# A change to a kernel

A Trainium2 kernel in Tile. Each change is traced through the code before it is run; then its result is given, and at the end why.

## The inputs

From the reference program:

~~~python
D_MODEL = 1024
BATCH = 1
SEQ = 512
DEPTH = 2
SSD_EXPAND = 2
SSD_INNER = SSD_EXPAND * D_MODEL
SSD_HEAD_DIM = 64
SSD_HEADS = SSD_INNER // SSD_HEAD_DIM
SSD_GROUPS = 4
SSD_STATE = 128
SSD_CONV = 5
SSD_CHUNK = 128
SSD_CONV_CH = SSD_INNER + 2 * SSD_GROUPS * SSD_STATE
DIFF_HEAD_DIM = 64
DIFF_HEADS = D_MODEL // (2 * DIFF_HEAD_DIM)
DIFF_WIDTH = DIFF_HEADS * 2 * DIFF_HEAD_DIM
Q_BLOCK = 128
ROPE_THETA = 10000.0
MEM_TOKENS = 256
CROSS_HEADS = 4
CROSS_HEAD_DIM = D_MODEL // CROSS_HEADS
CROSS_WIDTH = CROSS_HEADS * CROSS_HEAD_DIM
N_BRANCH = 3
IN_COLS = (SSD_INNER + SSD_CONV_CH + 2 * SSD_HEADS + 4 * DIFF_WIDTH
           + 2 * CROSS_WIDTH + N_BRANCH * D_MODEL)
DEEPNORM_ALPHA = (2 * DEPTH) ** 0.25
DEEPNORM_BETA = (8 * DEPTH) ** -0.25
NORM_EPS = 1e-5
kernel_name = 'hybrid_ssd_diffattn_memxattn_deepnorm'
~~~

The reference program's inputs, by name, type and shape:

~~~text
x: float32 [1, 512, 1024]
mem: float32 [1, 256, 1024]
positions: int32 [1, 512]
w_in: float32 [2, 1024, 14400]
conv_w: float32 [2, 5, 3072]
conv_b: float32 [2, 3072]
dt_bias: float32 [2, 2, 32]
a_log: float32 [2, 2, 32]
d_skip: float32 [2, 32]
ssd_norm_w: float32 [2, 2048]
diff_lam: float32 [2, 4, 64]
diff_norm_w: float32 [2, 128]
w_mem_kv: float32 [2, 1024, 2048]
w_br_ssd: float32 [2, 2048, 1024]
w_br_diff: float32 [2, 1024, 1024]
w_br_cross: float32 [2, 1024, 1024]
gate_b: float32 [2, 3, 1024]
w_out: float32 [2, 1024, 1024]
ln_g: float32 [2, 1024]
ln_b: float32 [2, 1024]
~~~

## The kernel

This version passes the check below. Parts that the changes do not touch are left out, as marked.

~~~python
import math
from contextlib import ExitStack
import numpy as np
import concourse.bass as bass
import concourse.bacc as bacc
import concourse.tile as tile
from concourse import mybir
from concourse.bass_utils import run_bass_kernel_spmd
F32 = mybir.dt.float32
F32R = mybir.dt.float32r
I32 = mybir.dt.int32
AF = mybir.ActivationFunctionType
ALU = mybir.AluOpType
AX = mybir.AxisListType
PSUM = bass.MemoryType.PSUM
DRAM = bass.MemoryType.DRAM
P = 128
S = 512
D = 1024
KC = D // P
NL = 2
M = 256
EPS = 1e-5
ALPHA = (2 * NL) ** 0.25
NH = 32
UZ, UXS, UB, UC, UQ, UK, UV, UDG, UCQ, UCG, UGL = 0, 16, 32, 36, 40, 48, 56, 64, 72, 80, 88
UMK, UMV, UBS, UBD, UBC, UO, NU = 112, 120, 128, 144, 152, 160, 168
PCW, PCB, PNW, PGB, PDN, PLG, PLB, PDS, NP_ = 0, 120, 144, 160, 184, 185, 193, 201, 217
CID, CTF, CTB, CON, CMK, CINV, CSG, NCST = 0, 128, 256, 384, 512, 768, 769, 770
AHEAD = {(0, 1): [(2, 0)], (0, 2): [(2, 1)], (0, 3): [(2, 2)], (1, 1): [(2, 3)], (1, 3): [(2, 4)],
         (2, 1): [(1, 0)], (2, 3): [(1, 1)], (3, 1): [(1, 2)], (3, 3): [(1, 3)]}
def bc(ap, shape):
    return ap.broadcast_to(shape)
class Net:
    def __init__(self, ctx, tc, a, out):
        self.tc, self.nc, self.a, self.out = tc, tc.nc, a, out
        self.plan = []
        E = ctx.enter_context
        pool = tc.tile_pool
        self.cp = E(pool(name="cp", bufs=1))
        self.wp = E(pool(name="wp", bufs=2))
        self.xp = E(pool(name="xp", bufs=1))
        self.dp = E(pool(name="dp", bufs=2, space=DRAM))
        self.pj = E(pool(name="pj", bufs=3, space=PSUM))
        self.pm = E(pool(name="pm", bufs=3, space=PSUM))
        self.pt = E(pool(name="pt", bufs=2, space=PSUM))
        self.n = 0
    def t(self, pool, shape, tag, dt=F32, bufs=None):
        self.n += 1
        kw = {} if bufs is None else {"bufs": bufs}
        return pool.tile(shape, dt, tag=tag, name=f"{tag}_{self.n}", **kw)
    def bank(self, pool, tag):
        return self.t(pool, [P, 512], tag)
    def tt(self, out, a, b, op, eng=None):
        (eng or self.nc.vector).tensor_tensor(out=out, in0=a, in1=b, op=op)
    def stt(self, out, a, s, b, op0, op1):
        self.nc.vector.scalar_tensor_tensor(out=out, in0=a, scalar=s, in1=b, op0=op0, op1=op1)
    def ts(self, out, a, s1, op0, s2=None, op1=None, eng=None):
        kw = {} if op1 is None else {"op1": op1}
        (eng or self.nc.vector).tensor_scalar(out=out, in0=a, scalar1=s1, scalar2=s2, op0=op0, **kw)
    def act(self, out, a, f=AF.Copy, **kw):
        self.nc.scalar.activation(out=out, in_=a, func=f, **kw)
    def split(self, h, l, x):
        self.act(h, x)
        self.tt(l, x, h, ALU.subtract)
    def mm(self, out, a, b, first=True, last=True):
        self.nc.tensor.matmul(out=out, lhsT=a, rhs=b, start=first, stop=last)
    def mm3(self, out, ah, al, bh, bl, first, last):
        self.mm(out, al, bh, first, False)
        self.mm(out, ah, bl, False, False)
        self.mm(out, ah, bh, False, last)
    def tr(self, out, x):
        self.nc.tensor.transpose(out=out, in_=x, identity=self.ident)
    def rsqrt(self, pool, x, n):
        y = self.t(pool, [P, n], "rs_y")
        u = self.t(pool, [P, n], "rs_u")
        q = self.t(pool, [P, n], "rs_q")
        self.ts(q.bitcast(I32), x.bitcast(I32), 1, ALU.logical_shift_right)
        self.ts(y.bitcast(I32), q.bitcast(I32), -1.0, ALU.mult, float(0x5F3759DF), ALU.add)
        self.ts(u, x, -0.5, ALU.mult)
        for _ in range(3):
            self.tt(q, y, y, ALU.mult)
            self.tt(q, q, u, ALU.mult)
            self.stt(y, q, 1.5, y, ALU.add, ALU.mult)
        return y
    def T(self, fn, unit=None):
        self.plan.append((unit, fn))
    def emit(self, look_raw=2, look=2):
        units = [u for u, _ in self.plan if u is not None]
        raws, done, k = {}, {}, 0
        def ahead(upto_raw, upto):
            for i in range(len(raws), min(upto_raw, len(units))):
                r = self.t(self.wp, [P, 1024], "wr", bufs=2)
                self.nc.sync.dma_start(out=r, in_=self.a["wu"][units[i][0], units[i][1]])
                raws[i] = r
            for i in range(len(done), min(upto, len(units))):
                h = self.t(self.wp, [P, 1024], "wh", F32R, bufs=3)
                l = self.t(self.wp, [P, 1024], "wl", F32R, bufs=3)
                self.split(h, l, raws[i])
                done[i] = (h, l)
        ahead(1, 1)
        self.setup()
        for u, fn in self.plan:
            ahead(k + look_raw + (u is not None), k + look + (u is not None))
            if u is None:
                fn()
            else:
                fn(*done[k])
                k += 1
    def proj(self, wh, wl, rh=None, rl=None, n=512):
        rh, rl = (self.xh, self.xl) if rh is None else (rh, rl)
        ps = self.bank(self.pj, "pj")
        for k in range(KC):
            c = slice(k * P, (k + 1) * P)
            self.mm3(ps[:, :n], wh[:, c], wl[:, c], rh[:, k, :], rl[:, k, :], k == 0, k == KC - 1)
        return ps[:, :n]
    def setup(self):
        nc, a = self.nc, self.a
        cst = self.t(self.cp, [P, NCST], "cst")
        self.ident = cst[:, CID:CID + P]
        self.tf = cst[:, CTF:CTF + P]
        self.tb = cst[:, CTB:CTB + P]
        self.ones = cst[:, CON:CON + P]
        self.msk = cst[:, CMK:CMK + 2 * P].rearrange("p (d q) -> p d q", d=2)
        self.xh = self.t(self.xp, [P, KC, S], "xh", F32R)
        self.xl = self.t(self.xp, [P, KC, S], "xl", F32R)
        with self.tc.tile_pool(name="s0", bufs=1, reuse_waits="tile") as sp:
            for k in range(KC):
                x0 = self.t(sp, [P, S], "x0", bufs=KC)
                nc.sync.dma_start(out=x0, in_=a["xT"][:, k, :])
                self.split(self.xh[:, k, :], self.xl[:, k, :], x0)
        nc.sync.dma_start(out=cst, in_=a["cst"])
        self.cst = cst
    def rope_tables(self, sp, tag):
        nc, cst = self.nc, self.cst
        MAGIC = 1.5 * 2.0 ** 23
        self.cos = self.t(self.cp, [P, S], "cos")
        self.sin = self.t(self.cp, [P, S], "sin")
        t0, t1 = (self.t(sp, [P, 4, S], tag) for _ in range(2))
        pi = t0[:, 0, :].bitcast(I32)
        nc.sync.dma_start(out=pi, in_=self.a["pos"].broadcast_to([P, S]))
        ang, m, m1 = (t0[:, i, :] for i in (1, 2, 3))
        r, k, tot = (t1[:, i, :] for i in (0, 1, 2))
        nc.vector.tensor_copy(out=ang, in_=pi)
        self.ts(ang, ang, cst[:, CINV:CINV + 1], ALU.mult)
        def bits(v, n):
            f, e = math.frexp(v)
            return math.ldexp(round(f * 2 ** n), e - n)
        tau = 2.0 * math.pi
        tau_lo = 2.4492935982947064e-16
        p1 = bits(tau, 12)
        p2 = bits(tau - p1, 12)
        p3 = tau - p1 - p2 + tau_lo
        def rnd(o, x, s):
            self.ts(o, x, s, ALU.mult, MAGIC, ALU.add)
            self.ts(o, o, MAGIC, ALU.subtract)
        def wrap(x):
            rnd(k, x, 1.0 / tau)
            for part in (p1, p2, p3):
                self.stt(x, k, -part, x, ALU.mult, ALU.add)
        rnd(m, ang, 1.0 / 4096.0)
        self.stt(tot, m, -4096.0, ang, ALU.mult, ALU.add)
        wrap(tot)
        rnd(m1, m, 1.0 / 1024.0)
        self.stt(m, m1, -1024.0, m, ALU.mult, ALU.add)
        for mult, e in ((m, 12), (m1, 22)):
            c = math.remainder(2.0 ** e, tau)
            c -= tau_lo * round((2.0 ** e - c) / tau)
            c1 = bits(c, 12)
            c2 = bits(c - c1, 12)
            c3 = c - c1 - c2
            self.ts(r, mult, c1, ALU.mult)
            wrap(r)
            for part in (c2, c3):
                self.stt(r, mult, part, r, ALU.mult, ALU.add)
            self.tt(tot, tot, r, ALU.add)
        wrap(tot)
        lim = 3.1415925
        self.ts(r, tot, 0.5, ALU.mult)
        self.ts(tot, tot, lim, ALU.min, -lim, ALU.max)
        self.act(self.sin, tot, AF.Sin)
        self.ts(self.sin, self.sin, cst[:, CSG:CSG + 1], ALU.mult)
        self.act(r, r, AF.Sin)
        self.tt(r, r, r, ALU.mult)
        self.ts(self.cos, r, -2.0, ALU.mult, 1.0, ALU.add)
    def layer_params(self, l):
        nc, a = self.nc, self.a
        pr = self.t(self.cp, [P, NP_], "pr", bufs=2)
        nc.sync.dma_start(out=pr, in_=a["pk"][l])
        self.par = pr
        self.hgb = self.t(self.cp, [P, 24], "hgb", bufs=2)
        self.ts(self.hgb, pr[:, PGB:PGB + 24], 0.5, ALU.mult)
        self.hcw = self.t(self.cp, [P, 144], "hcw", bufs=2)
        self.ts(self.hcw, pr[:, PCW:PCW + 144], 0.5, ALU.mult)
    def mem_kv(self, l):
        def load(mp):
            self.mp = mp
            self.mh = self.t(mp, [P, KC, M], "mh", F32R, bufs=1)
            self.ml = self.t(mp, [P, KC, M], "ml", F32R, bufs=1)
            for k in range(0, KC, 2):
                m0 = self.t(mp, [P, 2, M], "m0", bufs=1)
                self.nc.sync.dma_start(out=m0, in_=self.a["memT"][:, k:k + 2, :])
                self.split(self.mh[:, k:k + 2, :], self.ml[:, k:k + 2, :], m0)
            self.dk = [self.t(self.dp, [KC, P, 2, M], f"dkv{i}") for i in range(2)]
        def job(i, j):
            def f(wh, wl):
                x = self.proj(wh, wl, self.mh, self.ml, M)
                if i:
                    v = self.t(self.mp, [P, M], "mv", bufs=2)
                    self.act(v, x)
                    x = self.bank(self.pt, "pt")[:, :M]
                    for k in range(2):
                        self.tr(x[:, k * P:(k + 1) * P], v[:, k * P:(k + 1) * P])
                o = self.t(self.mp, [P, 2, M], "mo", F32R, bufs=2)
                self.split(o[:, 0, :], o[:, 1, :], x)
                self.nc.sync.dma_start(out=self.dk[i][j], in_=o.bitcast(F32))
            return f, (l, (UMV if i else UMK) + j)
        return load, job
    def dt_tables(self, l):
        nc, a, sp = self.nc, self.a, self.xp
        scr = self.t(self.sp, [P, 4 * S], "yh")
        scw = self.t(self.sp, [P, 4 * S], "yl", F32R)
        at = [0]
        def take(n, c=None):
            o = scr[:, at[0]:at[0] + n]
            at[0] += n
            return o if c is None else o.rearrange("p (c h) -> p c h", c=c)
        w = take(KC * 64, KC)
        nc.sync.dma_start(out=w, in_=a["wdt"][l])
        wh = scw[:, :KC * 64].rearrange("p (k h) -> p k h", k=KC)
        wl = scw[:, KC * 64:2 * KC * 64].rearrange("p (k h) -> p k h", k=KC)
        self.split(wh, wl, w)
        al = take(64)
        nc.sync.dma_start(out=al, in_=a["alog"][l:l + 1].broadcast_to([P, 64]))
        db = take(64)
        nc.sync.dma_start(out=db, in_=a["dtb"][l:l + 1].broadcast_to([P, 64]))
        self.act(al, al, AF.Exp)
        N = 256
        ps = self.bank(self.pj, "pj")
        for k in range(KC):
            self.mm3(ps[:64], wh[:, k, :], wl[:, k, :], self.xh[:, k, :], self.xl[:, k, :], k == 0, k == KC - 1)
        xc = self.t(self.sp, [64, S], "acc", bufs=2)
        self.act(xc, ps[:64])
# ... lines 244 to 247 left out
        x = take(256, 4)
        self.tt(x, pt[:, :N].rearrange("p (c h) -> p c h", c=4), bc(db[:, None, :], [P, 4, 64]), ALU.add)
        e = take(256, 4)
        z = take(256, 4)
# ... lines 252 to 264 left out
        da = take(256, 4)
        self.stt(da, dt, -1.0, bc(al[:, None, :], [P, 4, 64]), ALU.mult, ALU.mult)
        cum = self.cum = self.t(sp, [P, 4, 64], "cum")
        wst = self.wst = self.t(sp, [P, 4, 64], "wst")
        dtot = self.dtot = self.t(sp, [P, 4, 64], "dtot")
        pc = self.bank(self.pm, "pm")
# ... lines 271 to 274 left out
        for d in range(2):
            self.mm(pv[:, 2 + d], self.ones, da[:, :, d * 32:(d + 1) * 32])
            ds_ = slice(d * 32, (d + 1) * 32)
            self.tt(wst[:, :, ds_], pv[:, 2 + d], cum[:, :, ds_], ALU.subtract)
            self.act(dtot[:, :, ds_], pv[:, 2 + d], AF.Exp)
        self.act(wst, wst, AF.Exp)
        self.tt(wst, wst, dt, ALU.mult)
        bi = self.bias = self.t(sp, [P, 4, 64], "bias")
        self.ts(bi, dt, 1e-37, ALU.max)
# ... lines 284 to 292 left out
        self.deb = self.t(self.dp, [64, S], "deb")
        nc.sync.dma_start(out=self.dab, in_=cT[:, 0, :])
        nc.sync.dma_start(out=self.deb, in_=cT[:, 1, :])
    def conv(self, ps, ci, out):
        sp = self.sp
        acc = self.t(sp, [P, S], "acc", bufs=2)
        th = self.t(sp, [P, S], "th", bufs=2)
        cw = lambda j: self.hcw[:, ci * 5 + j:ci * 5 + j + 1]
        self.act(acc, ps, AF.Identity, scale=cw(2), bias=self.hcw[:, 120 + ci:121 + ci])
        for j in (-2, -1, 1, 2):
            o, i = slice(max(0, -j), S - max(0, j)), slice(max(0, j), S - max(0, -j))
            self.stt(acc[:, o], ps[:, i], cw(2 + j), acc[:, o], ALU.mult, ALU.add)
        self.act(th, acc, AF.Tanh)
        self.stt(out, th, 1.0, acc, ALU.add, ALU.mult)
    def ssd(self, l):
        nc = self.nc
        def begin():
            self.layer_params(l)
            self.br = self.t(self.xp, [P, KC, S], "mrg")
            self.sp_ctx = ExitStack()
            sp = self.sp = self.sp_ctx.enter_context(self.tc.tile_pool(name="ssdp", bufs=1, reuse_waits="tile"))
            self.sqa = self.t(sp, [P, S], "sqa")
            nc.gpsimd.memset(self.sqa, 0.0)
        def bpart(g):
            def f(wh, wl):
                self.bC = self.t(self.sp, [P, S], "bC")
                self.conv(self.proj(wh, wl), 16 + g, self.bC)
                pt = self.bank(self.pt, "pt")
                for c in range(4):
                    self.tr(pt[:, c * P:(c + 1) * P], self.bC[:, c * P:(c + 1) * P])
                self.bT = self.t(self.sp, [P, S], "bT")
                self.act(self.bT, pt)
            return f
        def cpart(g):
            def f(wh, wl):
                self.cC = self.t(self.sp, [P, S], "cC", bufs=2)
                self.conv(self.proj(wh, wl), 20 + g, self.cC)
                pg = self.bank(self.pm, "pm")
                for c in range(4):
                    q = slice(c * P, (c + 1) * P)
                    self.mm(pg[:, q], self.bC[:, q], self.cC[:, q])
                self.gs = self.t(self.sp, [P, 4, P], "gs", bufs=2)
                self.act(self.gs, pg.rearrange("p (c q) -> p c q", c=4))
                self.xsT = self.t(self.sp, [P, 4, S], "xsT", bufs=2)
                self.xsC = {}
            return f
        def xpart(g, b):
            def f(wh, wl):
                xc = self.xsC[b] = self.t(self.sp, [P, S], f"xsC{b}")
                self.conv(self.proj(wh, wl), 4 * g + b, xc)
                pt = self.bank(self.pt, "pt")
                for c in range(4):
                    self.tr(pt[:, c * P:(c + 1) * P], xc[:, c * P:(c + 1) * P])
                self.act(self.xsT[:, :, b * P:(b + 1) * P], pt.rearrange("p (c e) -> p c e", c=4))
            return f
        def states(g):
            def f():
                sp = self.sp
                self.prev = {}
                for d, order in ((0, (0, 1, 2)), (1, (3, 2, 1))):
                    hs = slice(d * 32 + g * 8, d * 32 + g * 8 + 8)
                    old = None
                    for c in order:
                        xw = self.t(sp, [P, 8, 64], "xw", bufs=2)
                        self.tt(xw, self.xsT[:, c, :].rearrange("p (h e) -> p h e", h=8),
                                bc(self.wst[:, c, hs, None], [P, 8, 64]), ALU.mult, nc.gpsimd)
                        ps = self.bank(self.pm, "pm")
                        self.mm(ps, self.bT[:, c * P:(c + 1) * P], xw)
                        pv = self.t(sp, [P, 8, 64], f"prev{d}{c}")
                        psv = ps.rearrange("p (h e) -> p h e", h=8)
                        if old is None:
                            self.act(pv, psv)
                        else:
                            self.tt(pv, old, bc(self.dtot[:, c, hs, None], [P, 8, 64]), ALU.mult)
                            self.tt(pv, pv, psv, ALU.add)
                        old = pv
                        self.prev[d, c + 1 if d == 0 else c - 1] = pv.rearrange("p h e -> p (h e)")
            return f
        def zpart(g, b):
            def f(wh, wl):
                ps = self.proj(wh, wl)
                th = self.t(self.sp, [P, S], "th", bufs=2)
                self.act(th, ps, AF.Tanh, scale=0.5)
                self.sz = self.t(self.sp, [P, S], "sz", bufs=2)
                self.stt(self.sz, th, 1.0, ps, ALU.add, ALU.mult)
            return f
        def ypart(g, b):
            def f():
                sp = self.sp
                if b == 0:
                    self.yh = self.t(sp, [P, 4, S], "yh", F32R)
                    self.yl = self.t(sp, [P, 4, S], "yl", F32R)
                eb = self.t(sp, [P, 2, S], "eb", bufs=2)
                for hh in range(2):
                    h = g * 8 + 2 * b + hh
                    src = self.deb.rearrange("(d h) q -> h d q", d=2)[h:h + 1]
                    nc.sync.dma_start(out=eb[hh * 64:(hh + 1) * 64], in_=src.broadcast_to([64, 2, S]))
                for d, cs in ((0, (1, 2, 3)), (1, (0, 1, 2))):
                    ps = self.bank(self.pm, "pm")
                    for c in cs:
                        q = slice(c * P, (c + 1) * P)
                        self.mm(ps[:, q], self.prev[d, c][:, b * P:(b + 1) * P], self.cC[:, q])
                    q = slice(cs[0] * P, (cs[2] + 1) * P)
                    self.tt(eb[:, d, q], ps[:, q], eb[:, d, q], ALU.mult)
                py = self.bank(self.pm, "pm")
                for hh in range(2):
                    h = g * 8 + 2 * b + hh
                    ab = self.t(sp, [P, 2, 4, P], "ab", bufs=2)
                    src = self.dab.rearrange("(d h) q -> h d q", d=2)[h:h + 1]
                    nc.sync.dma_start(out=ab.rearrange("p d c q -> p d (c q)"), in_=src.broadcast_to([P, 2, S]))
                    self.tt(ab, ab, bc(self.msk[:, :, None, :], [P, 2, 4, P]), ALU.min)
                    for d in range(2):
                        for c in range(4):
                            j = 32 * d + h
                            self.act(ab[:, d, c, :], ab[:, d, c, :], AF.Exp, bias=self.bias[:, c, j:j + 1])
                    self.tt(ab[:, 0], ab[:, 0], ab[:, 1], ALU.add)
                    m = self.t(sp, [P, 4, P], "m", bufs=2)
                    self.tt(m, ab[:, 0], self.gs, ALU.mult)
                    for c in range(4):
                        e = slice(b * P + hh * 64, b * P + hh * 64 + 64)
                        self.mm(py[hh * 64:(hh + 1) * 64, c * P:(c + 1) * P], self.xsT[:, c, e], m[:, c, :])
                y = self.t(sp, [P, S], "y", bufs=2)
                self.stt(y, self.xsC[b], self.par[:, PDS + 4 * g + b:PDS + 4 * g + b + 1], py, ALU.mult, ALU.add)
                self.tt(y[:, P:], y[:, P:], eb[:, 0, P:], ALU.add)
                self.tt(y[:, :3 * P], y[:, :3 * P], eb[:, 1, :3 * P], ALU.add)
                self.tt(y, y, self.sz, ALU.mult)
                nw = self.par[:, PNW + 4 * g + b:PNW + 4 * g + b + 1]
                self.act(self.yh[:, b, :], y, scale=nw)
                self.stt(self.yl[:, b, :], y, nw, self.yh[:, b, :], ALU.mult, ALU.subtract)
                sq = self.t(sp, [P, S], "sq", bufs=1)
                self.act(sq, y, AF.Square)
                self.tt(self.sqa, self.sqa, sq, ALU.add, nc.gpsimd)
            return f
        def wpart(g, u):
            def f(wh, wl):
                yh, yl = self.yhl[g]
                for i in range(2):
                    ps = self.bank(self.pj, "pj")
                    for k in range(4):
                        c = slice(k * 256 + i * P, k * 256 + (i + 1) * P)
                        self.mm3(ps, wh[:, c], wl[:, c], yh[:, k, :], yl[:, k, :], k == 0, k == 3)
                    o = self.br[:, 2 * u + i, :]
                    if g == 0:
                        self.act(o, ps)
                    else:
                        self.tt(o, o, ps, ALU.add)
            return f
        def keep(g):
            def f():
                self.yhl = {g: (self.yh, self.yl)}
            return f
        def norm():
            sp = self.sp
            pt = self.bank(self.pt, "pt")
# ... lines 447 to 452 left out
            for c in range(4):
                self.mm(pr[:, c * P:(c + 1) * P], bc(r[:, c:c + 1], [P, P]), self.ident)
            self.rB = self.t(sp, [P, S], "acc", bufs=2)
            self.act(self.rB, pr)
        def gpart(j):
            def f(wh, wl):
                self.gt[j] = self.gate(self.sp, wh, wl, 0, j, "th" if j % 4 < 2 else "sz")
            return f
        def fin(j):
            def f():
                t, o = self.gt.pop(j), self.br[:, j, :]
                self.stt(t, t, 1.0, self.rB, ALU.add, ALU.mult)
                self.tt(o, o, t, ALU.mult)
            return f
        def close():
            self.mrg = self.br
            self.sp_ctx.close()
        ahead = AHEAD
        self.ahead_gates = {ij for v in ahead.values() for ij in v}
        self.dgt = {}
        self.T(begin)
        for g in range(4):
            jobs = [(bpart(g), (l, UB + g)), (cpart(g), (l, UC + g))]
            jobs += [(xpart(g, b), (l, UXS + 4 * g + b)) for b in range(4)]
            for i, (fn, u) in enumerate(jobs):
                self.T(fn, u)
                if g == 0 and i == 2:
                    self.T(lambda: self.dt_tables(l))
                if g and i > 1:
                    self.T(wpart(g - 1, i - 2), (l, UBS + 4 * (g - 1) + i - 2))
            self.T(states(g))
            for b in range(4):
                self.T(zpart(g, b), (l, UZ + 4 * g + b))
                self.T(ypart(g, b))
                for i, j in ahead.get((g, b), ()):
                    self.gate_ahead(l, i, j, lambda: self.sp, "th")
            self.T(keep(g))
        self.gt = {}
        self.T(norm)
        for j in range(3):
            self.T(gpart(j), (l, UGL + j))
        for u in range(4):
            self.T(wpart(3, u), (l, UBS + 12 + u))
        for j in range(KC):
            if j + 3 < KC:
                self.T(gpart(j + 3), (l, UGL + j + 3))
            self.T(fin(j))
        self.T(close)
    def gate(self, pool, wh, wl, i, j, tag, bufs=2):
        ps = self.proj(wh, wl)
        t = self.t(pool, [P, S], tag, bufs=bufs)
        self.act(t, ps, AF.Tanh, scale=0.5, bias=self.hgb[:, 8 * i + j:8 * i + j + 1])
        return t
    def gate_ahead(self, l, i, j, pool, tag):
        def f(wh, wl):
            t = self.gate(pool(), wh, wl, i, j, tag)
            d = self.dgt[i, j] = self.t(self.dp, [P, S], f"dgt{i}{j}")
            self.nc.sync.dma_start(out=d, in_=t)
        self.T(f, (l, UGL + 8 * i + j))
    def branch_out(self, l, pool, i, ub, y, tags):
        st = {}
        def g(j):
            def f(wh, wl):
                st[j] = self.gate(pool(), wh, wl, i, j, tags[j // 2])
            return f
        def r(j):
            def f():
                st[j] = self.t(pool(), [P, S], tags[j // 2], bufs=2)
                self.nc.sync.dma_start(out=st[j], in_=self.dgt.pop((i, j)))
            return f
        def b(j):
            def f(wh, wl):
                yh, yl = y()
                ps = self.proj(wh, wl, yh, yl)
                t = st.pop(j)
                self.stt(t, t, 1.0, ps, ALU.add, ALU.mult)
                o = self.mrg[:, j, :]
                self.tt(o, o, t, ALU.add)
            return f
        for j in range(KC):
            if (i, j) in self.ahead_gates:
                self.T(r(j))
            else:
                self.T(g(j), (l, UGL + 8 * i + j))
        for j in range(KC):
            self.T(b(j), (l, ub + j))
    def cross(self, l):
        nc = self.nc
        def begin():
            self.cp_ctx = ExitStack()
            cp = self.crp = self.cp_ctx.enter_context(self.tc.tile_pool(name="crossp", bufs=2, reuse_waits="tile"))
            if load is not None:
                load(cp)
                self.rope_tables(cp, "cw")
            self.cy = [self.t(cp, [P, KC, S], f"cy{i}", F32R, bufs=1) for i in range(2)]
            self.mkv, self.cw = {}, {}
        def fetch(i, h):
            def f():
                t = self.mkv[i] = self.t(self.crp, [P, 2, 2, M], f"mkv{i}", F32R)
                nc.sync.dma_start(out=t.bitcast(F32), in_=self.dk[i][2 * h:2 * h + 2].rearrange("j p s m -> p j s m"))
            return f
        def qpart(h, i):
            def f(wh, wl):
                if i == 0:
                    self.cq = self.t(self.crp, [P, 2, 2, S], "cq", F32R)
                ps = self.proj(wh, wl)
                self.split(self.cq[:, 0, i, :], self.cq[:, 1, i, :], ps)
            return f
        def att(h):
            def f():
                cp = self.crp
                cq, mk = self.cq, self.mkv[0]
                cw = self.cw[h] = self.t(cp, [P, 2, 2, S], "cw", F32R)
                for qp in range(2):
                    ps = self.bank(self.pm, "pm")
                    for i in range(2):
                        q = slice((2 * qp + i) * P, (2 * qp + i + 1) * P)
                        for k in range(2):
                            self.mm3(ps[:, i * M:(i + 1) * M], cq[:, 0, k, q], cq[:, 1, k, q],
                                     mk[:, k, 0, :], mk[:, k, 1, :], k == 0, k == 1)
                    mx = self.t(cp, [P, 2], "cmx")
                    sm = self.t(cp, [P, 2], "csm")
                    psv = ps.rearrange("p (i m) -> p i m", i=2)
                    nc.vector.reduce_max(out=mx, in_=psv, axis=AX.X)
                    self.ts(mx, mx, -1.0 / 16.0, ALU.mult)
                    p = self.t(cp, [P, 2, M], "cpp")
                    for i in range(2):
                        self.act(p[:, i, :], psv[:, i, :], AF.Exp, scale=1.0 / 16.0, bias=mx[:, i:i + 1],
                                 accum_out=sm[:, i:i + 1])
                    nc.vector.reciprocal(out=sm, in_=sm)
                    for i in range(2):
                        self.ts(p[:, i, :], p[:, i, :], sm[:, i:i + 1], ALU.mult, 0.5, ALU.mult)
                    pt = self.bank(self.pt, "pt")
                    for k in range(2):
                        for i in range(2):
                            self.tr(pt[:, (2 * k + i) * P:(2 * k + i + 1) * P], p[:, i, k * P:(k + 1) * P])
                    q = slice(2 * qp * P, 2 * (qp + 1) * P)
                    self.split(cw[:, 0, :, q], cw[:, 1, :, q], pt.rearrange("p (k q) -> p k q", k=2))
            return f
        def opart(h, i):
            def f(wh, wl):
                cp, mv = self.crp, self.mkv[1]
                j = 2 * h + i
                ps = self.proj(wh, wl)
                th = self.t(cp, [P, S], "cth")
                self.act(th, ps, AF.Tanh, scale=0.5)
                self.stt(th, th, 1.0, ps, ALU.add, ALU.mult)
                po = self.bank(self.pm, "pm")
                for k in range(2):
                    e = slice(k * P, (k + 1) * P)
                    self.mm3(po, mv[:, i, 0, e], mv[:, i, 1, e], self.cw[h][:, 0, k, :], self.cw[h][:, 1, k, :],
                             k == 0, k == 1)
                self.tt(th, th, po, ALU.mult)
                self.split(self.cy[0][:, j, :], self.cy[1][:, j, :], th)
            return f
        load, job = self.mem_kv(l) if l == 0 else (None, None)
        def kv(i, h):
            if job is not None:
                for j in range(2):
                    self.T(*job(i, 2 * h + j))
            self.T(fetch(i, h))
        self.T(begin)
        for h in range(5):
            if h < 4:
# ... lines 617 to 627 left out
    def diff(self, l):
        nc = self.nc
        lam0 = 0.8 - 0.6 * math.exp(-0.3 * l)
        def begin():
            self.df_ctx = ExitStack()
            fp = self.fp = self.df_ctx.enter_context(self.tc.tile_pool(name="diffp", bufs=2, reuse_waits="tile"))
            self.dy = [self.t(fp, [P, KC, S], f"dy{i}", F32R, bufs=1) for i in range(2)]
            lq = self.t(fp, [P, 4, 64], "lq", bufs=1)
            nc.sync.dma_start(out=lq, in_=self.a["lam"][l:l + 1].broadcast_to([P, 4, 64]))
            lp = self.t(fp, [P, 2, 64], "lp", bufs=1)
            lv = lq.rearrange("p (i j) e -> p i j e", j=2)
            self.tt(lp, lv[:, :, 0, :], lv[:, :, 1, :], ALU.mult)
            ls = self.t(fp, [P, 2], "ls", bufs=1)
            nc.vector.reduce_sum(out=ls, in_=lp, axis=AX.X)
            self.act(ls, ls, AF.Exp)
            self.nlam = self.t(fp, [P, 1], "nlam", bufs=1)
            self.tt(self.nlam, ls[:, 1:2], ls[:, 0:1], ALU.subtract)
            self.ts(self.nlam, self.nlam, -lam0, ALU.add)
            self.dnw = self.t(fp, [P, 1], "dnw", bufs=1)
            self.ts(self.dnw, self.par[:, PDN:PDN + 1], 0.5 * (1.0 - lam0), ALU.mult)
            self.qk, self.v, self.sdg = {}, {}, {}
        def rope(h, nm):
            def f(wh, wl):
                fp = self.fp
                ps = self.proj(wh, wl)
                x = self.t(fp, [P, S], "rx")
                self.act(x, ps)
                sw = self.t(fp, [P, S], "rsw")
                for i in range(4):
                    nc.sync.dma_start(out=sw[32 * i:32 * i + 32], in_=x[32 * (i ^ 1):32 * (i ^ 1) + 32])
                o = self.t(fp, [P, S], "ro", bufs=1)
                self.tt(o, ps, self.cos, ALU.mult)
                self.tt(sw, sw, self.sin, ALU.mult)
                self.tt(o, o, sw, ALU.add)
                oh = self.t(fp, [P, S], "rt", F32R, bufs=3)
                ol = self.t(fp, [P, S], "rt", F32R, bufs=3) if nm == "q" else self.t(fp, [P, S], "rl", F32R)
                self.split(oh, ol, o)
                st = [self.t(fp, [P, S], f"st{nm}{c}", F32R) for c in range(2)]
                for c in range(2):
                    half = slice(64 * c, 64 * c + 64)
                    for i in range(2):
                        src = ol if nm == "q" and i != c else oh
                        nc.sync.dma_start(out=st[c][64 * i:64 * i + 64].bitcast(F32), in_=src[half].bitcast(F32))
                self.qk[h, nm] = (st, ol)
            return f
        def vpart(h):
            def f(wh, wl):
                fp = self.fp
                ps = self.proj(wh, wl)
                x = self.t(fp, [P, S], "rx")
                self.act(x, ps)
                pt = self.bank(self.pt, "pt")
                for c in range(4):
                    self.tr(pt[:, c * P:(c + 1) * P], x[:, c * P:(c + 1) * P])
                v = self.v[h] = [self.t(fp, [P, S], f"v{i}", F32R) for i in range(2)]
                self.split(v[0], v[1], pt)
            return f
        def gpart(h):
            def f(wh, wl):
                fp = self.fp
                ps = self.proj(wh, wl)
                th = self.t(fp, [P, S], "fth")
                self.act(th, ps, AF.Tanh, scale=0.5)
                g = self.sdg[h] = self.t(fp, [P, S], "sdg")
                self.stt(g, th, 1.0, ps, ALU.add, ALU.mult)
            return f
        def att(h):
            def f():
                fp = self.fp
                (q, _), (k, kl) = self.qk[h, "q"], self.qk[h, "k"]
                v, y = self.v[h], self.sdg[h]
                po = self.bank(self.pm, "pm")
                s0 = self.t(fp, [P, 4], "fs0")
                for qp in range(2):
                    wT = [self.t(fp, [P, 4, 2 * P], f"wT{i}", F32R) for i in range(2)]
                    for i in range(2):
                        qc = 2 * qp + i
                        qs = slice(qc * P, (qc + 1) * P)
                        mx = self.t(fp, [P, 2], "fmx")
                        sm = self.t(fp, [P, 2], "fsm")
                        pp = self.t(fp, [P, 2, S], "fpp")
                        for c in range(2):
                            ps = self.bank(self.pm, "pm")
                            half = slice(64 * c, 64 * c + 64)
                            self.mm(ps, q[c][:, qs], k[c], True, False)
                            self.mm(ps, q[c][half, qs], kl[half, :], False, True)
                            nc.vector.reduce_max(out=mx[:, c:c + 1], in_=ps, axis=AX.X)
                            self.ts(mx[:, c:c + 1], mx[:, c:c + 1], -0.125, ALU.mult)
                            self.act(pp[:, c, :], ps, AF.Exp, scale=0.125, bias=mx[:, c:c + 1],
                                     accum_out=s0[:, qc:qc + 1] if c == 0 else sm[:, 1:2])
                        nc.vector.reciprocal(out=sm[:, 1:2], in_=sm[:, 1:2])
                        self.ts(sm[:, 1:2], sm[:, 1:2], s0[:, qc:qc + 1], ALU.mult, self.nlam, ALU.mult)
                        self.stt(pp[:, 0, :], pp[:, 1, :], sm[:, 1:2], pp[:, 0, :], ALU.mult, ALU.add)
                        pt = self.bank(self.pt, "pt")
                        for kc in range(4):
                            self.tr(pt[:, kc * P:(kc + 1) * P], pp[:, 0, kc * P:(kc + 1) * P])
                        o = slice(i * P, (i + 1) * P)
                        self.split(wT[0][:, :, o], wT[1][:, :, o], pt.rearrange("p (k q) -> p k q", k=4))
                    for kc in range(4):
                        e = slice(kc * P, (kc + 1) * P)
                        self.mm3(po[:, 2 * qp * P:2 * (qp + 1) * P], v[0][:, e], v[1][:, e],
                                 wT[0][:, kc, :], wT[1][:, kc, :], kc == 0, kc == 3)
                sq = self.t(fp, [P, S], "fth")
                self.act(sq, po, AF.Square)
                self.stt(y, po, self.dnw, y, ALU.mult, ALU.mult)
                pt = self.bank(self.pt, "pt")
                for c in range(4):
                    self.mm(pt[:, c:c + 1], sq[:, c * P:(c + 1) * P], self.ones[:, 0:1])
                nc.vector.reciprocal(out=s0, in_=s0)
                ms = self.t(fp, [P, 4], "fms")
                self.stt(ms, pt[:, 0:4], 1.0 / 128.0, s0, ALU.mult, ALU.mult)
                self.tt(ms, ms, s0, ALU.mult)
                self.ts(ms, ms, EPS, ALU.add)
                r = self.rsqrt(fp, ms, 4)
                self.tt(r, r, s0, ALU.mult)
                pr = self.bank(self.pm, "pm")
                for c in range(4):
                    self.mm(pr[:, c * P:(c + 1) * P], bc(r[:, c:c + 1], [P, P]), self.ident)
                self.tt(y, y, pr, ALU.mult)
                self.split(self.dy[0][:, h, :], self.dy[1][:, h, :], y)
            return f
        self.T(begin)
        for h in range(9):
            if h < 8:
                self.T(rope(h, "q"), (l, UQ + h))
                self.T(rope(h, "k"), (l, UK + h))
            if h:
                self.T(att(h - 1))
            if h < 8:
                self.T(vpart(h), (l, UV + h))
                self.T(gpart(h), (l, UDG + h))
        self.branch_out(l, lambda: self.fp, 1, UBD, lambda: self.dy, ("rx", "rsw", "stk0", "stk1"))
        self.T(lambda: self.df_ctx.close())
    def wout(self, l, load):
        nc = self.nc
        last = l == NL - 1
        def begin():
            self.op_ctx = ExitStack()
            op = self.op = self.op_ctx.enter_context(self.tc.tile_pool(name="outp", bufs=2, reuse_waits="tile"))
            self.rT = self.t(op, [P, 4, D], "rT", bufs=1)
            if last:
                self.gb = [self.t(op, [P, D], "gb", bufs=4) for _ in range(2)]
                for i in range(2):
                    nc.sync.dma_start(out=self.gb[i], in_=self.a["lngb"][l, i:i + 1].broadcast_to([P, D]))
            else:
                load(op)
            mh = self.t(op, [P, KC, S], "mgh", F32R, bufs=1)
            ml = self.t(op, [P, KC, S], "mgl", F32R, bufs=1)
            self.mg = (mh, ml)
            for j in range(KC):
                self.split(mh[:, j, :], ml[:, j, :], self.mrg[:, j, :])
        def part(j):
            def f(wh, wl):
                ps = self.proj(wh, wl, *self.mg)
                r = self.t(self.op, [P, S], "rC")
                self.ts(r, self.xl[:, j, :].bitcast(F32), ALPHA, ALU.mult)
                self.stt(r, self.xh[:, j, :].bitcast(F32), ALPHA, r, ALU.mult, ALU.add)
                self.stt(r, ps, 0.5, r, ALU.mult, ALU.add)
                pt = self.bank(self.pt, "pt")
                for c in range(4):
                    self.tr(pt[:, c * P:(c + 1) * P], r[:, c * P:(c + 1) * P])
                self.act(self.rT[:, :, j * P:(j + 1) * P], pt.rearrange("p (c e) -> p c e", c=4))
            return f
        def norm():
            op = self.op
            st = self.t(op, [P, 4, 4, 6], "bst", bufs=1)
            mv = self.t(op, [P, 4, 2], "bmv", bufs=1)
            ve = self.t(op, [P, 4], "bve", bufs=1)
            for c in range(4):
                for i in range(4):
                    nc.vector.bn_stats(out=st[:, c, i, :], in_=self.rT[:, c, i * 256:(i + 1) * 256])
                nc.vector.bn_aggr(out=mv[:, c, :], in_=st[:, c])
            self.ts(ve, mv[:, :, 1], EPS, ALU.add)
            r = self.rsqrt(op, ve, 4)
            self.stt(ve, mv[:, :, 0], -1.0, r, ALU.mult, ALU.mult)
            for c in range(4):
                if c % 2 or last:
                    self.act(self.rT[:, c, :], self.rT[:, c, :], AF.Identity, scale=r[:, c:c + 1], bias=ve[:, c:c + 1])
                else:
                    self.ts(self.rT[:, c, :], self.rT[:, c, :], r[:, c:c + 1], ALU.mult, ve[:, c:c + 1], ALU.add)
                if last:
                    self.tt(self.rT[:, c, :], self.rT[:, c, :], self.gb[0], ALU.mult)
                    self.tt(self.rT[:, c, :], self.rT[:, c, :], self.gb[1], ALU.add)
                    nc.sync.dma_start(out=self.out[c * P:(c + 1) * P, :], in_=self.rT[:, c, :])
            if not last:
                for j in range(KC):
                    pt = self.bank(self.pt, "pt")
                    for c in range(4):
                        self.tr(pt[:, c * P:(c + 1) * P], self.rT[:, c, j * P:(j + 1) * P])
                    x = self.t(op, [P, S], "rC")
                    g, b = self.par[:, PLG + j:PLG + j + 1], self.par[:, PLB + j:PLB + j + 1]
                    if j % 2:
                        self.act(x, pt, AF.Identity, scale=g, bias=b)
                    else:
                        self.ts(x, pt, g, ALU.mult, b, ALU.add)
                    self.split(self.xh[:, j, :], self.xl[:, j, :], x)
        return begin, [(part(j), (l, UO + j)) for j in range(KC)], norm, lambda: self.op_ctx.close()
    def build(self):
        for l in range(NL):
            self.ssd(l)
            self.cross(l)
            self.diff(l)
            load, job = self.mem_kv(l + 1) if l + 1 < NL else (None, None)
            begin, parts, norm, end = self.wout(l, load)
            self.T(begin)
            fill = []
            if job is not None:
                fill = [job(i, j) for i in range(2) for j in range(KC)]
            for fn, u in fill[:2] + parts:
                self.T(fn, u)
            self.T(norm)
            for fn, u in fill[2:]:
                self.T(fn, u)
            self.T(end)
        self.emit()
def pack(x, mem, positions, w_in, conv_w, conv_b, dt_bias, a_log, d_skip, ssd_norm_w, diff_lam, diff_norm_w,
         w_mem_kv, w_br_ssd, w_br_diff, w_br_cross, gate_b, w_out, ln_g, ln_b):
    A = np.ascontiguousarray
    def units(w):
        return w.reshape(KC, P, -1, P).transpose(2, 1, 0, 3).reshape(-1, P, 1024)
    wu = []
    for l in range(NL):
        bs = w_br_ssd[l].reshape(4, 4, P, 4, 256).transpose(0, 3, 2, 1, 4).reshape(16, P, 1024)
        wu.append(np.concatenate([
            units(np.concatenate([w_in[l][:, :5120], w_in[l][:, 5184:]], axis=1)),
            units(w_mem_kv[l]), bs, units(w_br_diff[l]), units(w_br_cross[l]), units(w_out[l])]))
    chan = lambda v: v.reshape(-1, P).T
    pk = []
    for l in range(NL):
        pk.append(np.concatenate([
            conv_w[l].reshape(5, 24, P).transpose(2, 1, 0).reshape(P, 120),
            chan(conv_b[l]), chan(ssd_norm_w[l]), chan(gate_b[l]), chan(diff_norm_w[l]),
# ... lines 860 to 863 left out
    cst[:, CID:CID + P] = np.eye(P)
    cst[:, CTF:CTF + P] = ar[:, None] <= ar[None, :]
    cst[:, CTB:CTB + P] = ar[:, None] >= ar[None, :]
    cst[:, CON:CON + P] = 1.0
    cst[:, CMK:CMK + P] = np.where(ar[:, None] <= ar[None, :], 0.0, -1e30)
    cst[:, CMK + P:CMK + 2 * P] = np.where(ar[:, None] >= ar[None, :], 0.0, -1e30)
    cst[:, CINV] = inv[ar % 32]
    cst[:, CSG] = np.where(ar % 64 < 32, -1.0, 1.0)
    return {
# ... lines 873 to 880 left out
        "lam": A(diff_lam),
        "lngb": A(np.stack([ln_g, ln_b], axis=1)),
        "cst": cst,
    }
def kernel(**inputs):
    arrays = pack(**{k: np.asarray(v) for k, v in inputs.items()})
    nc = bacc.Bacc("TRN2", target_bir_lowering=False, num_devices=1)
    a = {k: nc.dram_tensor(k, v.shape, mybir.dt.from_np(v.dtype), kind="ExternalInput").ap()
         for k, v in arrays.items()}
    out = nc.dram_tensor("out", (S, D), F32, kind="ExternalOutput").ap()
    with tile.TileContext(nc) as tc:
        with ExitStack() as ctx:
            Net(ctx, tc, a, out).build()
    r = run_bass_kernel_spmd(nc, [arrays], core_ids=[0])
    return r.results[0]["out"].reshape(1, S, D)
~~~

## The check

Each version is built for the chip and then run in the instruction-level simulator with its race detector on. The run must end, and the outputs must be finite and agree with the reference within bounds. A version can fail by a data race, a semaphore race, a deadlock, NaN or inf, wrong values, a read of memory that it has not written, or a refusal by the build. The simulator fills memory that was never written with NaN and refuses most reads of bytes that still belong to an earlier tile. Tile gives a tile its slot at its first write; tiles of one tag take their slots in the order in which the code first writes them, while other ready work may be reordered; a deadlock over slots is found when the kernel is built. The race detector takes semaphore waits and drains, with what follows from them, as order. Queue order serves between TensorE's matmuls and transposes, except in the row-tile case below; on another engine it does not order a compute instruction's write after an earlier compute instruction's read, whatever the distance. It also counts as data races, when nothing orders them, two engines on one PSUM bank and 32-partition quadrant, reads included; two matmuls from different row tiles of one tiling mode into one bank and quadrant; and two Pool instructions in which different Q7 cores both read or both write the same 16 partitions, the cores being counted from each operand's start partition. A wait on an engine's compute instruction covers its earlier compute instructions. Most reads of SBUF or PSUM bytes last written under another tensor's name are refused, padding included.

## Change 1, to the kernel above

~~~diff
--- before.py
+++ after.py
@@ -112,7 +112,8 @@
         ps = self.bank(self.pj, "pj")
         for k in range(KC):
             c = slice(k * P, (k + 1) * P)
-            self.mm3(ps[:, :n], wh[:, c], wl[:, c], rh[:, k, :], rl[:, k, :], k == 0, k == KC - 1)
+            h, l = (rh[k], rl[k]) if isinstance(rh, list) else (rh[:, k, :], rl[:, k, :])
+            self.mm3(ps[:, :n], wh[:, c], wl[:, c], h, l, k == 0, k == KC - 1)
         return ps[:, :n]
     def setup(self):
         nc, a = self.nc, self.a
@@ -193,12 +194,13 @@
         self.hcw = self.t(self.cp, [P, 144], "hcw", bufs=2)
         self.ts(self.hcw, pr[:, PCW:PCW + 144], 0.5, ALU.mult)
     def mem_kv(self, l):
-        def load(mp):
+        def load(mp, big="mhl", raw="m0", out="mo", tmp="mv"):
             self.mp = mp
-            self.mh = self.t(mp, [P, KC, M], "mh", F32R, bufs=1)
-            self.ml = self.t(mp, [P, KC, M], "ml", F32R, bufs=1)
+            self.mtags = out, tmp
+            m = self.t(mp, [P, 2, KC, M], big, F32R, bufs=1)
+            self.mh, self.ml = m[:, 0], m[:, 1]
             for k in range(0, KC, 2):
-                m0 = self.t(mp, [P, 2, M], "m0", bufs=1)
+                m0 = self.t(mp, [P, 2, M], raw, bufs=2)
                 self.nc.sync.dma_start(out=m0, in_=self.a["memT"][:, k:k + 2, :])
                 self.split(self.mh[:, k:k + 2, :], self.ml[:, k:k + 2, :], m0)
             self.dk = [self.t(self.dp, [KC, P, 2, M], f"dkv{i}") for i in range(2)]
@@ -206,12 +208,12 @@
             def f(wh, wl):
                 x = self.proj(wh, wl, self.mh, self.ml, M)
                 if i:
-                    v = self.t(self.mp, [P, M], "mv", bufs=2)
+                    v = self.t(self.mp, [P, M], self.mtags[1], bufs=2)
                     self.act(v, x)
                     x = self.bank(self.pt, "pt")[:, :M]
                     for k in range(2):
                         self.tr(x[:, k * P:(k + 1) * P], v[:, k * P:(k + 1) * P])
-                o = self.t(self.mp, [P, 2, M], "mo", F32R, bufs=2)
+                o = self.t(self.mp, [P, 2, M], self.mtags[0], F32R, bufs=2)
                 self.split(o[:, 0, :], o[:, 1, :], x)
                 self.nc.sync.dma_start(out=self.dk[i][j], in_=o.bitcast(F32))
             return f, (l, (UMV if i else UMK) + j)
@@ -355,7 +357,7 @@
                     for c in order:
                         xw = self.t(sp, [P, 8, 64], "xw", bufs=2)
                         self.tt(xw, self.xsT[:, c, :].rearrange("p (h e) -> p h e", h=8),
-                                bc(self.wst[:, c, hs, None], [P, 8, 64]), ALU.mult, nc.gpsimd)
+                                bc(self.wst[:, c, hs, None], [P, 8, 64]), ALU.mult)
                         ps = self.bank(self.pm, "pm")
                         self.mm(ps, self.bT[:, c * P:(c + 1) * P], xw)
                         pv = self.t(sp, [P, 8, 64], f"prev{d}{c}")
@@ -485,7 +487,7 @@
                 self.T(zpart(g, b), (l, UZ + 4 * g + b))
                 self.T(ypart(g, b))
                 for i, j in ahead.get((g, b), ()):
-                    self.gate_ahead(l, i, j, lambda: self.sp, "th")
+                    self.gate_ahead(l, i, j, lambda: self.sp, "tg")
             self.T(keep(g))
         self.gt = {}
         self.T(norm)
@@ -509,7 +511,7 @@
             d = self.dgt[i, j] = self.t(self.dp, [P, S], f"dgt{i}{j}")
             self.nc.sync.dma_start(out=d, in_=t)
         self.T(f, (l, UGL + 8 * i + j))
-    def branch_out(self, l, pool, i, ub, y, tags):
+    def branch_out(self, l, pool, i, ub, y, tags, after=None):
         st = {}
         def g(j):
             def f(wh, wl):
@@ -536,13 +538,15 @@
                 self.T(g(j), (l, UGL + 8 * i + j))
         for j in range(KC):
             self.T(b(j), (l, ub + j))
+            if after is not None:
+                self.T(lambda j=j: after(j))
     def cross(self, l):
         nc = self.nc
         def begin():
             self.cp_ctx = ExitStack()
             cp = self.crp = self.cp_ctx.enter_context(self.tc.tile_pool(name="crossp", bufs=2, reuse_waits="tile"))
             if load is not None:
-                load(cp)
+                load(cp, raw="cpp")
                 self.rope_tables(cp, "cw")
             self.cy = [self.t(cp, [P, KC, S], f"cy{i}", F32R, bufs=1) for i in range(2)]
             self.mkv, self.cw = {}, {}
@@ -756,30 +760,35 @@
             if h < 8:
                 self.T(vpart(h), (l, UV + h))
                 self.T(gpart(h), (l, UDG + h))
-        self.branch_out(l, lambda: self.fp, 1, UBD, lambda: self.dy, ("rx", "rsw", "stk0", "stk1"))
-        self.T(lambda: self.df_ctx.close())
+        self.mg = ([], [])
+        def merged(j):
+            fp = self.fp
+            for i, (mg, tags) in enumerate(zip(self.mg, (("wT0", "wT1"), ("fpp", "v0", "v1")))):
+                if tags[0] == "fpp" and j >= 4:
+                    mg.append(self.t(fp, [P, S], tags[1 + (j - 4) // 2], F32R))
+                else:
+                    if j % 2 == 0:
+                        self.mgt[i] = self.t(fp, [P, 2, S], tags[j // 4], F32R)
+                    mg.append(self.mgt[i][:, j % 2, :])
+            self.split(self.mg[0][j], self.mg[1][j], self.mrg[:, j, :])
+        self.mgt = [None, None]
+        self.branch_out(l, lambda: self.fp, 1, UBD, lambda: self.dy, ("rx", "rsw", "stk0", "stk1"), merged)
     def wout(self, l, load):
         nc = self.nc
         last = l == NL - 1
         def begin():
-            self.op_ctx = ExitStack()
-            op = self.op = self.op_ctx.enter_context(self.tc.tile_pool(name="outp", bufs=2, reuse_waits="tile"))
-            self.rT = self.t(op, [P, 4, D], "rT", bufs=1)
+            op = self.op = self.fp
+            self.rT = self.t(op, [P, 4, D], "dy0", bufs=1)
             if last:
-                self.gb = [self.t(op, [P, D], "gb", bufs=4) for _ in range(2)]
-                for i in range(2):
-                    nc.sync.dma_start(out=self.gb[i], in_=self.a["lngb"][l, i:i + 1].broadcast_to([P, D]))
+                gb = self.t(op, [P, 4, D], "dy1", bufs=1)
+                self.gb = gb[:, 0, :], gb[:, 1, :]
+                nc.sync.dma_start(out=gb[:, :2, :], in_=self.a["lngb"][l:l + 1].broadcast_to([P, 2, D]))
             else:
-                load(op)
-            mh = self.t(op, [P, KC, S], "mgh", F32R, bufs=1)
-            ml = self.t(op, [P, KC, S], "mgl", F32R, bufs=1)
-            self.mg = (mh, ml)
-            for j in range(KC):
-                self.split(mh[:, j, :], ml[:, j, :], self.mrg[:, j, :])
+                load(op, "dy1", "rsw", "stq0", "fth")
         def part(j):
             def f(wh, wl):
                 ps = self.proj(wh, wl, *self.mg)
-                r = self.t(self.op, [P, S], "rC")
+                r = self.t(self.op, [P, S], "rx")
                 self.ts(r, self.xl[:, j, :].bitcast(F32), ALPHA, ALU.mult)
                 self.stt(r, self.xh[:, j, :].bitcast(F32), ALPHA, r, ALU.mult, ALU.add)
                 self.stt(r, ps, 0.5, r, ALU.mult, ALU.add)
@@ -814,14 +823,14 @@
                     pt = self.bank(self.pt, "pt")
                     for c in range(4):
                         self.tr(pt[:, c * P:(c + 1) * P], self.rT[:, c, j * P:(j + 1) * P])
-                    x = self.t(op, [P, S], "rC")
+                    x = self.t(op, [P, S], "rx")
                     g, b = self.par[:, PLG + j:PLG + j + 1], self.par[:, PLB + j:PLB + j + 1]
                     if j % 2:
                         self.act(x, pt, AF.Identity, scale=g, bias=b)
                     else:
                         self.ts(x, pt, g, ALU.mult, b, ALU.add)
                     self.split(self.xh[:, j, :], self.xl[:, j, :], x)
-        return begin, [(part(j), (l, UO + j)) for j in range(KC)], norm, lambda: self.op_ctx.close()
+        return begin, [(part(j), (l, UO + j)) for j in range(KC)], norm, lambda: self.df_ctx.close()
     def build(self):
         for l in range(NL):
             self.ssd(l)
~~~

### Trace

1. The diff, in order.
   - `proj`: accepts `rh`/`rl` as lists and indexes by k.
   - `mem_kv.load`: one tile `big` [P,2,8,256] replaces mh and ml; raw gets bufs=2; the tags of `mo`/`mv` become parameters.
   - `states`: the `xw` multiply moves from Pool to Vector.
   - `gate_ahead`: tag "th" becomes "tg" in ssdp.
   - `branch_out`: an `after` callback follows each `b(j)`.
   - `cross`: `load(cp, raw="cpp")`.
   - `diff`: `self.mg = ([], [])`, `merged(j)` in slots of wT0, wT1, fpp, v0, v1; diffp is no longer closed here.
   - `wout`: outp is gone; rT is in dy0, gb or mem in dy1, r in rx; diffp closes at the end.

2. `proj`. For tensors, `isinstance(rh, list)` is false and the slices are as before. `m[:, 0]` is [P,8,256], so `rh[:, k, :]` is [P,256], matching `ps[:, :256]`. With lists, each entry is [P,512] in F32R. The local names h and l shadow nothing used later.

3. `load` in cross. cpp is [P,2,M] F32 with two slots, and m0 has the same shape. Four loads rotate over two slots, each released after its split. `att` takes cpp later. Tag mhl is 16384 bytes, what mh plus ml took.

4. `xw` on Vector. The operands are SBUF, three dims, all starting at partition 0, so no two inputs differ in quadrant. The reader is the matmul `self.mm(ps, self.bT..., xw)`, whose dependency Tile tracks. Closed.

5. Space of ssdp with tg, in bytes.
   - cp: cst 3104, cos and sin 4096, pr 1792, hgb 192, hcw 1152: 10336.
   - wp: 8192 + 12288 + 12288 = 32768.
   - xp: xh and xl 32768, mrg 16384, cum/wst/dtot/bias 4096: 53248.
   - ssdp in KiB: sqa 2, bC 2, bT 2, cC 4, gs 4, xsT 16, xsC 8, acc 4, th 4, xw 4, prev 12, sz 4, yh 8, yl 8, eb 8, ab 8, m 4, y 4, sq 2, tg 4: 112, or 114688.
   - Sum 211040. The Trainium skill's SBUF page gives about 208 KiB usable, 212992. The printed part fits by about 1,800; norm and part of dt_tables are left out and may add small tiles.

6. Space of diffp. In KiB: dy 32, wT 16, fpp 8, four st tags 16, v 8, rx 4, rsw 4, ro 2, rt 6, rl 4, fth 4, sdg 4, lq 1, lp 0.5: 109.5, plus about 1 of small tiles. With 94 below it, about 205. It fits.

7. Slots for `merged` in layer 0. For i=0, j=0 and 2 take wT0, j=4 and 6 take wT1: two tiles each, two slots, [P,2,512] being the size of [P,4,256]. For i=1, j=0 and 2 take fpp; j=4,5 take v0; j=6,7 take v1. No third tile in any tag. att(7) has finished with these since `b(0)` reads dy for all eight k, dy[7] included. Closed for slots in layer 0.

8. Layer 0 `begin` of wout. rT in dy0 waits for `b(7)` to finish reading dy[0]; mem in dy1 likewise. m0 in rsw: the gate tiles of j=2,3 were consumed by b(2), b(3). r in rx: j=0,1 were consumed. mo in stq0 [P,512] and mv in fth match the sizes. gb on layer 1 is [P,2,1024] inside [P,4,1024]; only the first half is written and read. No missing write.

9. When does `self.mg = ([], [])` run? It stands in the body of `diff(l)`, beside `self.branch_out(...)`, not in a function given to `self.T`. `build` loops `for l in range(NL)` over ssd, cross, diff, wout and only then calls `self.emit()`. So diff(0) makes a pair of lists, diff(1) replaces it, and afterwards nothing runs from the plan until both are done. At emission both layers see the one pair made by diff(1).

10. Emission, layer 0. `merged(0)` appends entry 0 and splits into `self.mg[0][0]`; `merged(7)` appends entry 7. Lists have length 8. The parts read entries 0 to 7. Correct. Then `self.df_ctx.close()` ends layer 0's diffp.

11. Emission, layer 1. `merged(0)` runs `mg.append(...)`, which lands at index 8, since nothing empties the list. The next line is `self.split(self.mg[0][j], self.mg[1][j], ...)` with j=0: this writes entry 0, layer 0's wT0 tile, and layer 0's fpp tile. `merged(3)` appends at 11, writes 3; `merged(7)` appends at 15, writes 7. Entries 8 to 15 are never written. The parts' `proj` reads `rh[k]` for k=0..7, again the layer 0 tiles.

12. Could that still be harmless? Values alone would survive: the write and the read name the same old tiles. But these belong to layer 0's pool, closed before layer 1. Each tile has a release that depends on all its accessors. The accessors of entry 0 now include layer 1's splits and the `UO` matmuls of layer 1. So that release cannot come before layer 1's output projection.

13. Who needs the bytes? Layer 1's ssdp, crossp and diffp are opened after the close at the same stack position, each filling over 109 KiB, so the old wT, fpp and v slots lie under their tiles. With `reuse_waits="tile"` the new tiles wait for the old overlapping ones to be released. Layer 1's SSD tiles would wait for the release of entry 0; that release waits for layer 1's `merged(0)` and parts; those wait for `mrg`, which layer 1's SSD makes. That is a cycle.

14. Alternatives. If the builder treats a use after the pool's close as an error, it is a refusal; if it takes the release at the close, the late accesses are untracked against overlapping tiles, giving a race or foreign bytes. The printed lines do not settle this part of the builder, but the rule that releases follow all accessors points to the cycle.

15. Weighing. Everything in layer 0 closes, as do the space sums on printed lines. The certain fault is the list made at planning time, so layer 1 addresses tiles of a closed pool. The forecast is a deadlock over slots found when the kernel is built, with a refusal or a race as less likely forms.

Verdict before the run: it deadlocks (chance of passing: 4 in 100).

### Result

The version deadlocked.

~~~text
DeadlockException: Deadlock detected!
Tile wh_1943_10745 (needed by I-10747, InstActivation from kernel.py::62) is waiting for a slot of tag 'wh' of pool 'wp' (bufs=3); all of that tag's slots are held by wh_1902_10511, wh_1912_10560, wh_1935_10698.
Tile wr_1976_10877 (needed by I-10878, InstDMACopy from kernel.py::94) is waiting for a slot of tag 'wr' of pool 'wp' (bufs=2); all of that tag's slots are held by wr_1942_10743, wr_1950_10790.
If the tiles on a line above must be live at the same time, raise bufs= for their tag or give some of them another tag.
  line 900, in kernel: with tile.TileContext(nc) as tc:
~~~

## Trying a fix

Steps 9, 11 and 13 found this. Counted over printed lines, layer 0 ends near number 1882, so wh_1943, waiting behind wh_1902, wh_1912 and wh_1935, likely belongs to layer 1's first SSD units. wr_1976 waits behind them. Each layer's emission needs a fresh `self.mg`.

~~~diff
--- before.py
+++ after.py
@@ -651,4 +651,5 @@
             self.ts(self.dnw, self.par[:, PDN:PDN + 1], 0.5 * (1.0 - lam0), ALU.mult)
             self.qk, self.v, self.sdg = {}, {}, {}
+            self.mg = ([], [])
         def rope(h, nm):
             def f(wh, wl):
@@ -761,5 +762,4 @@
                 self.T(vpart(h), (l, UV + h))
                 self.T(gpart(h), (l, UDG + h))
-        self.mg = ([], [])
         def merged(j):
             fp = self.fp
~~~

The planned `begin` of `diff` now empties the lists in each layer, so layer 1 splits into and reads its own diffp tiles, and layer 0's release no longer depends on layer 1. No tile, slot or byte is added. What remains is whatever the deadlock hid: layer 1's output norm with `gb` in dy1. It looks sound in the printed lines, so a pass is expected. Chance of passing: 88 in 100.

The patched version passed the check.

The run confirms that emptying `self.mg` at emission removes the deadlock; the patched version was not run on a chip. The fault is cured, with no order added and no part of the change given up. The count near 1882 leaves out the tiles made in lines that are not printed, so it is only approximate.

## Why change 1 failed

In Tile, a tile's release depends on all its accessors, and a later pool over the same bytes waits for that release. A tile kept on `self` across a pool's close therefore ties the next layer's space to its own last use. Before the change, `wout` set `self.mg = (mh, ml)` in its `begin`, at emission, so every layer read tiles of its own open pool.

On a chip. The build stops while the instructions are being ordered, so no program exists and nothing reaches a chip.

The trace in hindsight. The forecast was right. Step 9 decided it by asking when the list is made, and steps 11 to 13 carried it to a slot cycle.
Step 13 is false in "each filling over 109 KiB": the printed layer 1 tiles of crossp come to about 88 KiB (cy 32, mkv 16, cq 16, cw 16, cpp 4, cth 4), with part of `cross` left out. The 112 KiB of ssdp and 109.5 of diffp recount correctly, and ssdp alone can carry the cycle.
Step 8 is false in "match the sizes" for mv: it takes 1 KiB in a 2 KiB fth slot, so it fits.
Step 5 rested partly on left-out lines; the patched version's pass shows that the space suffices. Step 14 guessed at alternatives; the failing run ended in a deadlock, not in the refusal or race named there.

To carry over. When a change keeps a list of tiles on `self` in a kernel that plans all layers before emitting any, check whether each line runs at planning or at emission, and whether a later layer can index tiles of a pool already closed.
